# A change to a kernel

A Trainium2 kernel in raw Bass. Each change is traced through the code before it is run; then its result is given, and at the end why.

## The inputs

From the reference program:

~~~python
D_MODEL = 1024
BATCH = 1
SEQ = 256
DEPTH = 2
HEAD_DIM = 64
MIX_WIDTH = D_MODEL
MOBA_HEADS = 6
MLSTM_HEADS = 4
SWA_Q_HEADS = 6
SWA_KV_HEADS = 2
MOBA_WIDTH = MOBA_HEADS * HEAD_DIM
MLSTM_WIDTH = MLSTM_HEADS * HEAD_DIM
SWA_Q_WIDTH = SWA_Q_HEADS * HEAD_DIM
SWA_KV_WIDTH = SWA_KV_HEADS * HEAD_DIM
MOBA_BLOCK = 256
MOBA_TOPK = 3
MOBA_Q_CHUNK = 64
MLSTM_CHUNK = 64
CONV_WIDTH = 4
SWA_WINDOW = 128
ROPE_THETA = 10000.0
D_FF = 4 * D_MODEL
NORM_EPS = 1e-6
IN_SPLITS = (MOBA_WIDTH, MOBA_WIDTH, MOBA_WIDTH, SWA_Q_WIDTH, SWA_KV_WIDTH, SWA_KV_WIDTH, 2 * MLSTM_WIDTH, MLSTM_WIDTH, MLSTM_WIDTH, MLSTM_HEADS, MLSTM_HEADS)
IN_WIDTH = sum(IN_SPLITS)
GRID_W = 64
CTX_LEN = 256
N_Q_HEADS = 8
N_KV_HEADS = 2
GQA_GROUP = N_Q_HEADS // N_KV_HEADS
ATTN_WIDTH = N_Q_HEADS * HEAD_DIM
KV_WIDTH = N_KV_HEADS * HEAD_DIM
CONV_GROUPS = 4
CONV_WIDTH_2 = CONV_GROUPS * 64
CONV_K = 3
FOURIER_GROUPS = 4
FOURIER_GROUP_DIM = 64
N_BRANCHES = 3
D_FF_2 = 4 * D_MODEL
Q_BLOCK = 128
def setup_inputs(seed=0):
    out = dict(first_inputs(seed))
    for name, value in second_inputs(seed + 1).items():
        if name != "x":
            out[name + "_2"] = value
    return out
def setup_inputs(seed=0):
    import zlib
    import numpy as np
    out = dict(_drawn_inputs(seed))
    spreads = {}
    factors = {'conv_b': 4.109,
     'igate_b': 41.654,
     'mlstm_norm': 4.577,
     'moba_q_norm': 8.0,
     'moba_k_norm': 8.0,
     'swa_q_norm': 8.0,
     'swa_k_norm': 8.0,
     'swa_sinks': 3.645,
     'ctx_2': 8.0,
     'c_ctx_2': 3.045,
     'b_mod_2': 4.688,
     'g_norm1_2': 4.441,
     'g_norm2_2': 3.526,
     'g_q_2': 8.0,
     'g_k_2': 8.0}
    for name, (base, spread) in spreads.items():
        noise = np.random.default_rng([zlib.crc32(name.encode()), seed]).standard_normal(out[name].shape)
        drawn = base * np.exp(spread * noise) if base else spread * noise
        out[name] = __import__('jax').numpy.asarray(drawn.astype(out[name].dtype))
    for name, factor in factors.items():
        out[name] = (out[name] * factor).astype(out[name].dtype)
    return out
~~~

## The kernel

This version passes the check below. Parts that the changes do not touch are left out, as marked.

~~~python
from contextlib import ExitStack
import numpy as np
import concourse.bass as bass
from concourse import mybir
F32 = mybir.dt.float32
F32R = mybir.dt.float32r
ALU = mybir.AluOpType
ACT = mybir.ActivationFunctionType
AX_X = mybir.AxisListType.X
P = 128
D = 1024
KT = D // P
S = 256
NT = S // P
DEPTH = 2
DH = 64
FF = 4 * D
EPS = 1e-6
ISC = DH ** -0.5
# ... lines 20 to 32 left out
N_IN2 = B_G + 3 * D
QH, KVH = 8, 2
# ... lines 35 to 44 stand in the diff
N_F, N_Q, N_K, N_V = 0, 256, 768, 896
M_SH, M_SC, M_GT = (0, 24), (8, 32), (16, 40)
class Pass:
    def __init__(self, p):
# ... lines 49 to 55 stand in the diff
        self.src = 3 * DEPTH + 4 * p + mini
        self.norm = 2 * DEPTH + 2 * p + mini
        self.pow = 4 * DEPTH + 3 * p + 2 * mini
        self.mlp = DEPTH + p
# ... lines 60 to 104 left out
def build(nc, a, out):
    with ExitStack() as ctx:
        at = [16512]
        def sb(name, shape, dt=F32, where=None):
            size = 4 * int(np.prod(shape[1:]))
            offset = at[0] if where is None else where
            if where is None:
                at[0] += (size + 31) // 32 * 32
            return nc.alloc_sbuf_tensor_at(name, shape, dt, offset=offset)
        def sem(name):
            return ctx.enter_context(nc.semaphore(name))
        RAW = sb("RAW", [P, RAW_N, CW])
        HI = sb("HI", [P, HL_N, CW], F32R)
        LO = sb("LO", [P, HL_N, CW], F32R)
        X = sb("X", [P, NT, D])
        AH = sb("AH", [P, KT, S], F32R)
        AL = sb("AL", [P, KT, S], F32R)
        at_yn = at[0]
        YN = sb("YN", [P, NT, D])
        at_z = at[0]
# ... lines 125 to 132 left out
        PAR = sb("PAR", [P, 256])
        MOD = sb("MOD", [P, DEPTH, 48, 2])
        GN = sb("GN", [P, DEPTH, 4, DH])
        MN = sb("MN", [P, DEPTH, ML_H * DH])
        IFB = sb("IFB", [P, DEPTH, 2 * ML_H])
# ... lines 138 to 144 stand in the diff
        RS = sb("RS", [P, 64])
        NHALF = sb("NHALF", [P, 64])
# ... lines 147 to 177 left out
        DG = sb("DG", [P, NT, ML_H, P], F32, at_ptm)
        SG = sb("SG", [P, 4, S], F32, at_ptm)
# ... lines 180 to 186 stand in the diff
        A12 = sb("A12", [P, 2, 2, S], F32, at_yn)
        YA = sb("YA", [P, NT, 512], F32, at_yn + 4096)
        UB = sb("UB", [P, 3, 2, S], F32, at_pm)
        TM = sb("TM", [P, 2, 512], F32, at_pt)
# ... lines 191 to 193 left out
        CTX = sb("CTX", [P, NT, D])
# ... lines 195 to 198 left out
        GTB = sb("GTB", [P, D])
# ... lines 200 to 207 left out
        PS = ctx.enter_context(nc.psum_tensor("PS", [P, 8, 512], F32))
        s_cst = sem("constants_loaded")
        s_xin = sem("x_loaded")
        s_raw = [sem(f"raw_loaded_{i}") for i in range(RAW_N)]
        s_hi = sem("chunk_high_done")
        s_lo = sem("chunk_split_done")
# ... lines 214 to 222 stand in the diff
        s_cs = sem("silu_c")
        s_av = sem("act_chain")
# ... lines 225 to 228 left out
        s_src = sem("transpose_source")
        s_tp = sem("transposed")
        s_thi = sem("activation_high")
        s_tlo = sem("activation_low")
# ... lines 233 to 236 left out
        s_qtc = sem("qk_transposed_copied")
        s_s = sem("scores")
        s_sm = sem("scores_masked")
        s_nb = sem("row_max")
        s_e = sem("exp_done")
        s_pt = sem("probs_transposed")
        s_pe = sem("probs_copied")
        s_o = sem("head_output")
        s_oe = sem("head_output_copied")
# ... lines 246 to 275 left out
        s_scl = sem("norm_scales")
# ... lines 277 to 300 left out
        def tiled(w, l, r, kt, c, n):
            return w[l, r:r + kt * P, c:c + n].rearrange("(a p) n -> p a n", p=P)
        def mlp_chunks(up, down, l):
            for i in range(4):
# ... lines 305 to 307 left out
                for j in (2 * i, 2 * i + 1):
                    for h in range(2):
                        yield tiled(down, l, 512 * j, 4, 512 * h, 512), 4, 512
# ... lines 311 to 318 stand in the diff
            for c in (C_LQK, C_LQK + 256):
# ... lines 320 to 327 stand in the diff
        def chunks2(q):
# ... lines 329 to 334 stand in the diff
            yield tiled(w, l, 0, KT, B_K, 256), KT, 256
            for j in range(6):
                yield from halves(w, l, B_G + 512 * j)
            for name in ("w_conv_out_2", "w_four_out_2"):
# ... lines 339 to 349 stand in the diff
        @block.sync
        def _(sp):
            sp.dma_start(X[:, :, :], a["x"][0].rearrange("(t p) d -> p t d", p=P)).then_inc(s_xin, 16)
            def load(c, k, src, kt, n):
                sp.wait_ge(s_lo, c + 1)
# ... lines 355 to 375 stand in the diff
                    load(c, c, src, kt, n)
            sp.wait_ge(s_out, 16)
        @block.gpsimd
        def _(pool):
# ... lines 380 to 389 left out
            pool.wait_ge(s_src, 3 * DEPTH - 1)
# ... lines 391 to 399 left out
        def _(act):
            def cast(dst, src):
                return nc.scalar.copy(dst, src)
            chain = [0]
            def link(ins):
                chain[0] += 1
                ins.then_inc(s_av, 1)
                act.wait_ge(s_av, chain[0])
            n_cst = [0]
            def const(dst, src):
# ... lines 410 to 415 stand in the diff
            const(PR0[72:80, :], a["c_ctx_2"].rearrange("(k p) -> k p", p=P))
            const(PR0[80:112, :], a["conv_w"].rearrange("l j (k p) -> (l j k) p", p=P))
            const(PR0[112:120, :], a["conv_b"].rearrange("l (k p) -> (l k) p", p=P))
# ... lines 419 to 430 left out
            assert n_cst[0] == N_CONST
            act.wait_ge(s_par, 1)
            cast(PAR[:, 0:120], PS[:, 6, 0:120])
# ... lines 434 to 439 stand in the diff
                n = chunk_words(k)
                cast(HI[:, k % HL_N, 0:n], RAW[:, k % RAW_N, 0:n]).then_inc(s_hi, 1)
            def ahead(c):
                if c + SPLIT_LEAD < NCH:
                    split(c + SPLIT_LEAD, c + SPLIT_LEAD)
# ... lines 445 to 448 left out
            def high(n, scale=None, shift=None, steps=range(4)):
                for s in steps:
                    act.wait_ge(s_tp, n + s - steps[0] + 1)
                    dst = AH[:, 2 * s:2 * s + 2, :].rearrange("p a n -> p (a n)")
                    if scale is None:
                        cast(dst, PS[:, 6 + s % 2, :]).then_inc(s_thi, 1)
# ... lines 455 to 461 left out
                    cast(dst, TMP[:, s % 2, :]).then_inc(s_thi, 1)
            def copy_group(pair, c, dst, n):
                act.wait_ge(s_used, c + 1 + HL_N)
# ... lines 465 to 471 stand in the diff
                        if j < 4:
                            act.wait_ge(s_used, c + 8 * i + j + 1 + HL_N)
                            nc.scalar.activation(RL[:, j % 2, :], PS[:, 4 + (u + j) % 2, :], ACT.Relu).then_inc(s_rl, 1)
                            act.wait_ge(s_rl, 16 * q + 4 * i + j + 1)
                            nc.scalar.activation(HIDH[:, j // 2, 2 * (j % 2):2 * (j % 2) + 2, :].rearrange("p a n -> p (a n)"),
                                                 RL[:, j % 2, :], ACT.Square).then_inc(s_hh, 1)
# ... lines 478 to 490 stand in the diff
                        copy_group(k // 2 % 2, c0 + k, Z[:, :, 512 * (k // 2):512 * (k // 2) + 512], 512)
                    if k == 3:
                        act.wait_ge(s_gfree, g0 + 4)
                        nc.scalar.activation(QK[:, :, 0:12, :].rearrange("p t h d -> p t (h d)"),
                                             Z[:, :, 0:768], ACT.Square)
                    if k == 6:
                        copy_group(1, c0 + k, Z[:, :, 1536:1792], 256)
                        act.wait_ge(s_gfree, g0 + 6)
                        nc.scalar.activation(QK[:, :, 12:NQK, :].rearrange("p t h d -> p t (h d)"),
                                             Z[:, :, C_SQ:C_SV], ACT.Square).then_inc(s_sq, 1)
                    if k in (7, 8):
                        act.wait_ge(s_used, c0 + k + 1 + HL_N)
                        j = k - 7
                        cast(XP[:, 2 * j:2 * j + 2, 3:3 + S],
                             PS[:, 4 + j, :].rearrange("p (a n) -> p a n", a=2)).then_inc(s_ufree, 1)
                    if k == 10:
                        copy_group(0, c0 + k, Z[:, :, Z_LV:Z_GATE], 512)
                        act.wait_ge(s_gfree, g0 + 7)
# ... lines 509 to 526 left out
                def head_out(h):
                    act.wait_ge(s_o, h0 + h + 1 + 2)
                    col = DH * h if h < MOBA_H else DH * (h + ML_H)
                    cast(YN[:, :, col:col + DH],
                         PS[:, 4 + h % 2, 0:128].rearrange("p (t d) -> p t d", t=2)).then_inc(s_oe, 1)
# ... lines 532 to 548 left out
                for j in range(3):
                    last = cast(PTM[:, j, :, :].rearrange("p a n -> p (a n)"), PS[:, 3 + j, :])
                last.then_inc(s_mtc, 1)
                nc.scalar.activation(Z[:, :, Z_LO:Z_GATE], Z[:, :, Z_LO:Z_GATE], ACT.Sigmoid).then_inc(s_so, 1)
# ... lines 553 to 566 stand in the diff
            def keys_out(qk, j, ctx):
                act.wait_ge(s_qt2, j + 1)
                cast(KTB[:, :, S * ctx:S * ctx + S],
                     PS[:, 6, :].rearrange("p (a n) -> p a n", a=2)).then_inc(s_qc2, 1)
            def gate_rows(n):
                act.wait_ge(s_gt, n + 1)
# ... lines 573 to 579 stand in the diff
                    high(q.t - 4, *norm_scale(q, 0, 1))
                    ahead(c0 - 1)
                    copy_group(1, c0 - 1, ZN[:, :, N_K:1024], 256)
                    act.wait_ge(s_gfree, q.g + 2)
# ... lines 584 to 588 left out
                    cast(QK2[:, :, 11, :], QK2[:, :, 8, :]).then_inc(s_qw2, 1)
                    keys_out(q.qk - 1, 3 * (q.qk - 1), 1)
                else:
# ... lines 592 to 597 stand in the diff
                    if k < 3:
                        act.wait_ge(s_used, c0 + k + 1 + HL_N)
                        cast(UB[:, k, :, :].rearrange("p a n -> p (a n)"), PS[:, 4 + (q.u + k) % 2, :]).then_inc(s_ufree, 1)
# ... lines 601 to 604 left out
                    if k == 6:
                        copy_group(0, c0 + k, ZN[:, :, N_K:1024], 256)
                        act.wait_ge(s_gfree, g0 + 3 + 2)
# ... lines 608 to 614 left out
                    if k == 7:
                        act.wait_ge(s_fy, q.p + 1)
                        cast(YF[:, :, :].rearrange("p a n -> p (a n)"), PS[:, 6, :]).then_inc(s_fyc, 1)
                    if k >= 8 and k % 2 == 0:
                        j = k // 2 - 4
                        act.wait_ge(s_used, c0 + k + 1 + HL_N)
# ... lines 621 to 623 left out
                    if k == 9:
                        act.wait_ge(s_qk2, q.qk + 1)
                        cast(QK2[:, :, 10, :], QK2[:, :, 9, :])
                        cast(QK2[:, :, 11, :], QK2[:, :, 8, :]).then_inc(s_qw2, 1)
# ... lines 628 to 632 left out
                    for v in units(k):
# ... lines 634 to 640 left out
                        if v >= 4:
                            h, t = divmod(v - 4, 2)
                            act.wait_ge(s_o2, q.att + v - 4 + 1 + 2)
                            cast(YA[:, t, DH * h:DH * h + DH], PS[:, 2 + v % 2, 0:DH]).then_inc(s_oe2, 1)
                act.wait_ge(s_yc, q.p + 1)
                act.wait_ge(s_fyc, q.p + 1)
                act.wait_ge(s_used, c0 + 19 + HL_N)
                cast(AH[:, 0:2, :], YC[:, :, :])
                cast(AH[:, 2:4, :], YF[:, :, :]).then_inc(s_yh, 1)
                high(q.t + 4, steps=(2, 3))
# ... lines 651 to 664 stand in the diff
        @block.vector
        def _(dve):
            chain = [0]
            def link(ins):
                chain[0] += 1
# ... lines 670 to 684 stand in the diff
                tt(LO[:, k % HL_N, 0:n], RAW[:, k % RAW_N, 0:n], HI[:, k % HL_N, 0:n].bitcast(F32),
                   ALU.subtract).then_inc(s_lo, 1)
            def ahead(c):
                if c + SPLIT_LEAD < NCH:
                    split(c + SPLIT_LEAD, c + SPLIT_LEAD)
            def norm(n, m, src):
                dve.wait_ge(s_ss, n + 1)
                ts(MS[:, 0:2], SSQ[:, :], 1.0 / D, EPS, ALU.mult, ALU.add).then_inc(s_ms, 1)
# ... lines 693 to 695 left out
                last.then_inc(s_src, 1)
            def low(n, scaled, steps=range(4)):
                for s in steps:
                    dve.wait_ge(s_thi, n + s - steps[0] + 1)
                    full = TMP[:, s % 2, :] if scaled else PS[:, 6 + s % 2, :]
                    tt(AL[:, 2 * s:2 * s + 2, :].rearrange("p a n -> p (a n)"), full,
                       AH[:, 2 * s:2 * s + 2, :].rearrange("p a n -> p (a n)").bitcast(F32),
                       ALU.subtract).then_inc(s_tlo, 1)
            def add_group(c, half, res=X, gate=None, g=None):
                dve.wait_ge(s_used, c + 1 + HL_N)
                cols = slice(512 * half, 512 * half + 512)
                src = [PS[:, 2 * half + t, :] for t in range(NT)]
                if gate is not None:
                    dve.wait_ge(s_gfree, g + 2)
                    for t in range(NT):
                        last = tt(TM[:, t, :], src[t], gate[:, cols], ALU.mult)
                    link(last)
                    src = [TM[:, t, :] for t in range(NT)]
# ... lines 714 to 720 stand in the diff
                        if j < 4:
                            cols = 2 * (j % 2)
                            hid = HIDH[:, j // 2, cols:cols + 2, :].rearrange("p a n -> p (a n)")
                            dve.wait_ge(s_rl, 16 * q + 4 * i + j + 1)
                            stt(U2[:, j % 2, :], PS[:, 4 + (u + j) % 2, :], 0.0, RL[:, j % 2, :], ALU.max,
                                ALU.mult).then_inc(s_ufree, 1)
                            dve.wait_ge(s_ufree, u + 4 * i + j + 1 + 2)
# ... lines 728 to 741 stand in the diff
                    ahead(c0 + k)
                    if k == 7:
# ... lines 744 to 746 left out
                        ts(MS[:, 0:2 * NQK], MS[:, 0:2 * NQK], 1.0 / DH, EPS, ALU.mult, ALU.add).then_inc(s_ms, 1)
# ... lines 748 to 865 left out
                ts(MS[:, 0:8], MS[:, 0:8], 1.0 / DH, EPS, ALU.mult, ALU.add).then_inc(s_ms, 1)
                dve.wait_ge(s_rs, 4 * l + 3)
                link(tt(hm, hm, RS[:, 0:8].rearrange("p (t h) -> p t h", t=NT).unsqueeze(3)
                        .to_broadcast((P, NT, ML_H, DH)), ALU.mult))
# ... lines 870 to 897 stand in the diff
                w = NT * (10 - h1)
                link(nc.vector.tensor_reduce(MS[:, 0:w].rearrange("p (t h) -> p t h", t=NT), QK2[:, :, h1:10, :],
                                             AX_X, ALU.add))
                ts(MS[:, 0:w], MS[:, 0:w], 1.0 / DH, EPS, ALU.mult, ALU.add).then_inc(s_ms, 1)
            def head_norm(q, m, h1, signal):
# ... lines 903 to 912 left out
                last.then_inc(s_qk2, 1) if signal else link(last)
            def gate_diagonals(q, n, factor):
                gt = MOD[:, q.layer, M_GT[n]:M_GT[n] + 8, q.stream]
                last = stt(DGB[:, :, :], gt.unsqueeze(2).to_broadcast((P, 8, P)), factor,
# ... lines 917 to 924 stand in the diff
                    head_squares(q, q.qk - 1, 8)
# ... lines 926 to 931 stand in the diff
                        dve.wait_ge(s_ufree, q.u + 3 + 2)
                        link(tt(CXP[:, :, 1:1 + S], UB[:, 1, :, :], UB[:, 2, :, :], ALU.mult))
# ... lines 934 to 978 left out
                last.then_inc(s_src, 1)
                low(q.t + 4, False, (2, 3))
                for k in range(19, 23):
                    b, halfs = ((0, (0, 1)), (1, (0, 1)), (2, (0,)), (2, (1,)))[k - 19]
                    ahead(c0 + k)
                    for half in halfs:
                        if b < 2 and half == 0:
                            dve.wait_ge(s_bg, 2 * q.p + b + 1)
                        else:
                            dve.wait_ge(s_used, c0 + k + 1 + HL_N)
# ... lines 989 to 993 left out
                        last.then_inc(s_gfree, 1)
                        if b > 0:
                            dve.wait_ge(s_gfree, g0 + 9 + 2 * b + half + 1 + 2)
                            for t in range(NT):
                                last = tt(M2[:, t, cols], M2[:, t, cols], TM[:, t, :], ALU.add)
                            if b == 2 and half == 1:
                                last.then_inc(s_src, 1)
                            else:
                                link(last)
# ... lines 1003 to 1028 stand in the diff
                    pe.wait_ge(s_tlo, n + s + 1)
                    for k in range(2):
                        for t in range(NT):
# ... lines 1032 to 1038 stand in the diff
                hi = HI[:, k % HL_N, 0:kt * n].rearrange("p (a n) -> p a n", a=kt)
                lo = LO[:, k % HL_N, 0:kt * n].rearrange("p (a n) -> p a n", a=kt)
                return hi, lo
            def tokens_out(c, k, bank, kt, n, ah, al, first, last):
                arrived(c)
                hi, lo = slot(k, kt, n)
                for t in range(NT):
                    o = PS[:, bank + t, 0:n]
                    for j in range(kt):
                        th, tl = ah[:, j, 128 * t:128 * t + 128], al[:, j, 128 * t:128 * t + 128]
                        mm(o, th, hi[:, j, :], start=first and j == 0, stop=False)
                        mm(o, th, lo[:, j, :], start=False, stop=False)
                        ins = mm(o, tl, hi[:, j, :], start=False, stop=last and j == kt - 1)
                ins.then_inc(s_used, 1)
            def features_out(c, k, bank, ah, al):
                arrived(c)
                hi, lo = slot(k, KT, 256)
# ... lines 1056 to 1062 left out
                ins.then_inc(s_used, 1)
            def group(g, c, k, n=512):
                pe.wait_ge(s_gfree, g + 1)
                for h in range(2):
# ... lines 1067 to 1088 stand in the diff
                tokens_out(c0 + 6, 6, 2, KT, 256, AH, AL, True, True)
                for j in range(2):
                    pe.wait_ge(s_ufree, u0 + j + 1)
# ... lines 1092 to 1098 stand in the diff
                    for k in range(2 if j < 5 else 1):
                        for t in range(NT):
# ... lines 1101 to 1105 left out
                pe.wait_ge(s_qtc, 6 * l + 6 + 2)
                pe.wait_ge(s_gfree, g0 + 6 + 2)
                pe.wait_ge(s_ufree, u0 + 2 + 2)
                def scores(h):
# ... lines 1110 to 1116 left out
                    pe.wait_ge(s_sm, h0 + h + 1)
                    mm(PS[:, h % 2, 0:128], q[:, 0:128], k[:, 0:128], start=True, stop=True)
                    mm(PS[:, h % 2, 128:384], q[:, 128:256], k, start=True, stop=True).then_inc(s_s, 1)
                def turn(h):
                    pe.wait_ge(s_e, h0 + h + 1)
                    pe.wait_ge(s_pe, h0 + h + 1)
# ... lines 1123 to 1151 left out
                pe.wait_ge(s_oe, h0 + 12 + 2)
# ... lines 1153 to 1166 left out
                for h in range(ML_H):
                    o0, o1 = PS[:, 6, 65 * h:65 * h + 65], PS[:, 7, 65 * h:65 * h + 65]
                    mm(o0, PTM[:, 0, h, :], V65[:, 0, h, :], start=True, stop=True)
# ... lines 1170 to 1192 stand in the diff
                    for k in range(2):
                        for t in range(NT):
# ... lines 1195 to 1198 left out
            def gate_rows(n):
                pe.wait_ge(s_dgb, n + 1)
                for j in range(2):
                    last = mm(PS[:, 6 + j, :], ONES, DGB[:, 4 * j:4 * j + 4, :].rearrange("p k n -> p (k n)"),
# ... lines 1203 to 1217 stand in the diff
                pe.wait_ge(s_gfree, g0 + 1)
                tokens_out(c0 + 3, c0 + 3, 0, KT, 256, AH, AL, True, True)
                pe.wait_ge(s_gfree, g0 + 2)
                for h in range(2):
                    half_group(c0 + 4 + h, c0 + 4 + h, 1, h)
                pe.wait_ge(s_gfree, g0 + 3)
# ... lines 1224 to 1231 left out
                for k in range(7, 19):
                    if k % 2:
                        pe.wait_ge(s_gfree, g0 + 3 + (k - 7) // 2 + 2)
# ... lines 1235 to 1248 left out
                    for v in units(k):
# ... lines 1250 to 1263 left out
                        if v >= 4:
# ... lines 1265 to 1267 left out
                            for j in range(n // 128):
                                last = mm(PS[:, 2 + v % 2, 0:DH], PTS[:, v % 2, 128 * j:128 * j + 128],
# ... lines 1270 to 1276 stand in the diff
                    arrived(c)
                    hi, lo = slot(c, 2, D)
                    for half in range(2):
                        pe.wait_ge(s_gfree, g0 + 9 + 2 * b + half + (2 if b == 0 and half == 0 else 1))
# ... lines 1281 to 1287 left out
                        last.then_inc(s_used if half else s_bg, 1)
                for half in range(2):
# ... lines 1290 to 1306 stand in the diff
          "w_four_out_2", "w_attn_out_2", "w_o_2", "w_ff1_2", "w_ff2_2"]
def kernel(**inputs):
# ... lines 1309 to 1311 left out
    arrays, args = {}, {}
    for name in INPUTS:
        v = np.ascontiguousarray(inputs[name])
        arrays[f"in_{name}"] = v
        args[name] = nc.dram_tensor(f"in_{name}", v.shape, mybir.dt.from_np(v.dtype), kind="ExternalInput").ap()
# ... lines 1317 to 1322 stand in the diff
~~~

## The check

Each version is built for the chip and then run in the instruction-level simulator with its race detector on. The run must end, and the outputs must be finite and agree with the reference within bounds. A version can fail by a data race, a semaphore race, a deadlock, NaN or inf, wrong values, a read of memory that it has not written, or a refusal by the build. The simulator fills memory that was never written with NaN and refuses most reads of bytes that still belong to an earlier tile.

## Change 1, to the kernel above

~~~diff
--- before.py
+++ after.py
@@ -35,10 +35,11 @@
 RAW_N, HL_N = 2, 4
 CW = 2048
 SPLIT_LEAD = 3
-CH1 = 48
+MODC = 4
+CH1 = 60
 GR1 = 10
 UC1 = 18
-LAST1 = 11
+LAST1 = MODC + 11
 CH2 = 59
 GR2 = 19
 UC2 = 19
@@ -49,7 +50,12 @@
         self.p, self.layer, self.stream = p, (0, 0, 1)[p], (1, 0, 0)[p]
         mini = p == 2
         self.mini = mini
-        self.c = CH1 * DEPTH + CH2 * p + mini
+        self.c = CH1 * DEPTH + (CH2 + 3 * MODC) * p + mini
+        self.mod = 0 if mini else MODC
+        self.mg = 12 + 6 * p
+        m = self.mod
+        self.c_in, self.c_br, self.c_o, self.c_mlp = (self.c + m, self.c + m + 19, self.c + 2 * m + 23,
+                                                      self.c + 3 * m + 27)
         self.g = GR1 * DEPTH + GR2 * p + mini
         self.u = UC1 * DEPTH + UC2 * p
         self.t = 12 * DEPTH + 14 * p + 4 * mini
@@ -138,7 +144,10 @@
         SK = sb("SK", [P, DEPTH, SWA_H])
         NSK = sb("NSK", [P, DEPTH, SWA_H])
         GQ2 = sb("GQ2", [P, DEPTH, 2, DH])
-        CS = sb("CS", [P, KT, 2])
+        CS = sb("CS", [P, 2, KT])
+        C4 = sb("C4", [P, KT, 4], F32R)
+        ROWS = sb("ROWS", [P, 512])
+        SEL = sb("SEL", [4, 2])
         SGC = sb("SGC", [P, 16])
         SSQ = sb("SSQ", [P, 2])
         MS = sb("MS", [P, 64])
@@ -180,7 +189,6 @@
         SO = sb("SO", [P, NT, ML_H * DH], F32, at_ptm)
         HIDH = sb("HIDH", [P, 2, 4, S], F32R, at_z)
         HIDL = sb("HIDL", [P, 2, 4, S], F32R, at_z + 8192)
-        WM = sb("WM", [P, 2, CW], F32, at_z + 16384)
         GA = sb("GA", [P, NT, 3 * D], F32, at_z)
         ZN = sb("ZN", [P, NT, 1024], F32, at_z + 24576)
         M2 = sb("M2", [P, NT, D], F32, at_z + 24576)
@@ -214,9 +222,11 @@
         s_used = sem("chunk_used")
         s_gfree = sem("group_evacuated")
         s_ufree = sem("ubank_evacuated")
-        s_mod = [sem(f"wmod_loaded_{i}") for i in range(2)]
-        s_modu = sem("wmod_used")
+        s_mrow = sem("mod_rows_copied")
+        s_mcol = sem("mod_columns")
         s_modc = sem("mod_copied")
+        s_c4 = sem("silu_c_split")
+        s_sel = sem("selector_loaded")
         s_init = sem("pool_constants")
         s_par = sem("params_transposed")
         s_parc = sem("params_copied")
@@ -311,8 +321,12 @@
         def halves(w, l, c):
             for h in range(2):
                 yield tiled(w, l, 512 * h, 4, c, 512), 4, 512
+        def mod_chunks(l, g):
+            for j in (g, g + 1):
+                yield from halves(a["w_mod_2"], l, 512 * j)
         def chunks1(l):
             w = a["w_in"]
+            yield from mod_chunks(0, 6 * l)
             for c in (0, 512, 1024):
                 yield from halves(w, l, c)
             yield tiled(w, l, 0, KT, 1536, 256), KT, 256
@@ -320,8 +334,10 @@
                 yield tiled(w, l, 0, KT, c, 256), KT, 256
             yield from halves(w, l, C_LV)
             yield tiled(w, l, 0, KT, C_GATE, 8), KT, 8
+            yield from mod_chunks(0, 6 * l + 2)
             for c in (0, 512):
                 yield from halves(a["w_out"], l, c)
+            yield from mod_chunks(0, 6 * l + 4)
             yield from mlp_chunks(a["w_up"], a["w_down"], l)
         def chunk_words(k):
             return KT * 8 if k < CH1 * DEPTH and k % CH1 == LAST1 else CW
@@ -329,6 +345,8 @@
             w, l = a["w_in_2"], q.layer
             if q.mini:
                 yield tiled(w, l, 0, KT, B_K, 256), KT, 256
+            if q.mod:
+                yield from mod_chunks(1, 6 * q.p)
             for c in (0, 256, 512, B_F):
                 yield tiled(w, l, 0, KT, c, 256), KT, 256
             yield from halves(w, l, B_Q)
@@ -339,11 +357,15 @@
                 yield tiled(a[name], l, 0, 2, 0, D), 2, D
             for j in range(2):
                 yield tiled(a["w_attn_out_2"], l, 0, 4, 512 * j, 512), 4, 512
+            if q.mod:
+                yield from mod_chunks(1, 6 * q.p + 2)
             for j in range(2):
                 yield from halves(a["w_o_2"], l, 512 * j)
+            if q.mod:
+                yield from mod_chunks(1, 6 * q.p + 4)
             yield from mlp_chunks(a["w_ff1_2"], a["w_ff2_2"], l)
-        NCH = CH1 * DEPTH + CH2 * 3 + 1
         LP = PASSES[-1]
+        NCH = LP.c + CH2
         def units(k):
             return range(2 * (k - 10), 2 * (k - 10) + (4 if k == 18 else 2)) if k >= 10 else ()
         block = ctx.enter_context(nc.Block())
@@ -355,21 +377,11 @@
                 dst = RAW[:, k % RAW_N, 0:kt * n].rearrange("p (a n) -> p a n", a=kt)
                 sp.dma_start(dst, src).then_inc(s_raw[k % RAW_N], 16)
             for l in range(DEPTH):
-                m = 0
                 for k, (src, kt, n) in enumerate(chunks1(l)):
                     load(CH1 * l + k, k, src, kt, n)
-                    if l == DEPTH - 1 and k == 16:
+                    if l == DEPTH - 1 and k == 24:
                         sp.wait_ge(s_src, 3 * l + 2)
                         sp.dma_start(CTX[:, :, :], a["ctx_2"][0].rearrange("(t p) d -> p t d", p=P)).then_inc(s_ctx, 16)
-                    if k >= 16:
-                        i, j = divmod(k - 16, 8)
-                        if j in (1, 3, 4, 5, 6, 7):
-                            if m == 0:
-                                sp.wait_ge(s_src, 3 * l + 2)
-                            sp.wait_ge(s_modu, 24 * l + m + 1)
-                            sp.dma_start(WM[:, m % 2, :].rearrange("p (a n) -> p a n", a=KT),
-                                         tiled(a["w_mod_2"], l, 0, KT, 256 * m, 256)).then_inc(s_mod[m % 2], 16)
-                            m += 1
             for q in PASSES:
                 for k, (src, kt, n) in enumerate(chunks2(q)):
                     c = q.c - q.mini + k
@@ -410,6 +422,7 @@
                 act.dma_start(dst, src).then_inc(s_cst, 16)
                 n_cst[0] += 1
             const(CT[:, :], a["constants"])
+            const(SEL[:, :], a["selector"])
             for name, row, n in (("ln1", 0, 16), ("ln2", 16, 16), ("g_norm1_2", 32, 16), ("g_norm2_2", 48, 16)):
                 const(PR0[row:row + n, :], a[name].rearrange("l (k p) -> (l k) p", p=P))
             const(PR0[64:72, :], a["c_2"].rearrange("l (k p) -> (l k) p", p=P))
@@ -434,6 +447,8 @@
             cast(PAR[:, 128:236], PS[:, 7, 0:108]).then_inc(s_parc, 1)
             act.wait_ge(s_parc, 1)
             nc.scalar.activation(SGC[:, :], PAR[:, 64:80], ACT.Sigmoid).then_inc(s_cs, 1)
+            act.wait_ge(s_cs, 2)
+            cast(C4[:, :, 0:2], CS[:, :, :].rearrange("p s k -> p k s")).then_inc(s_c4, 1)
             def split(c, k):
                 act.wait_ge(s_raw[k % RAW_N], 16 * (c // RAW_N + 1))
                 act.wait_ge(s_used, c + 1)
@@ -465,7 +480,15 @@
                 for t in range(NT):
                     last = cast(dst[:, t, :], PS[:, 2 * pair + t, 0:n])
                 last.then_inc(s_gfree, 1)
-            def mlp(q, c, u, ahead):
+            def modulation(g, c):
+                for j in range(MODC):
+                    ahead(c + j)
+                    if j % 2:
+                        act.wait_ge(s_used, c + j + 1 + HL_N)
+                        if g + j // 2 > 0:
+                            act.wait_ge(s_mcol, g + j // 2)
+                        cast(ROWS[0:4, :], PS[0:4, 4 + j // 2, :]).then_inc(s_mrow, 1)
+            def mlp(q, c, u):
                 for i in range(4):
                     for j in range(8):
                         ahead(c + 8 * i + j)
@@ -478,13 +501,14 @@
             for c in range(SPLIT_LEAD):
                 split(c, c)
             for l in range(DEPTH):
-                c0, g0, u0, t0, h0 = CH1 * l, GR1 * l, UC1 * l, 3 * l, 12 * l
+                c0, g0, u0, t0, h0 = CH1 * l + MODC, GR1 * l, UC1 * l, 3 * l, 12 * l
                 if l == 0:
                     act.wait_ge(s_xin, 16)
                 else:
                     act.wait_ge(s_gfree, g0 + 2)
                 sum_squares(X)
                 high(4 * t0, lambda k: PAR[:, 8 * l + k:8 * l + k + 1])
+                modulation(6 * l, c0 - MODC)
                 for k in range(12):
                     ahead(c0 + k)
                     if k in (1, 3, 5):
@@ -553,14 +577,15 @@
                 act.wait_ge(s_h, l + 1)
                 nc.scalar.activation(CV[:, 0:2, :], HM[:, :, :], ACT.Square).then_inc(s_hsq, 1)
                 high(4 * t0 + 4)
+                modulation(6 * l + 2, c0 + 12)
                 for k in range(12, 16):
-                    ahead(c0 + k)
+                    ahead(c0 + MODC + k)
                 act.wait_ge(s_gfree, g0 + 8 + 2)
                 sum_squares(X)
                 high(4 * t0 + 8, lambda k: PAR[:, 16 + 8 * l + k:17 + 8 * l + k])
-                mlp(l, c0 + 16, u0 + 2, ahead)
+                modulation(6 * l + 4, c0 + MODC + 16)
+                mlp(l, c0 + 2 * MODC + 16, u0 + 2)
             act.wait_ge(s_ctx, 16)
-            act.wait_ge(s_scl, 1)
             def norm_scale(q, n, stream):
                 return (lambda k: SCL[:, q.layer, n, k, stream:stream + 1],
                         lambda k: MOD[:, q.layer, M_SH[n] + k, stream:stream + 1])
@@ -573,7 +598,8 @@
                 cast(GTB[:, 0:512], PS[:, 6, :])
                 cast(GTB[:, 512:1024], PS[:, 7, :]).then_inc(s_gtc, 1)
             for q in PASSES:
-                c0, g0, R = q.c, q.g, CTX if q.stream else X
+                c0, g0, R = q.c_in, q.g, CTX if q.stream else X
+                act.wait_ge(s_scl, q.layer + 1)
                 if q.mini:
                     act.wait_ge(s_gfree, q.g - 1 + 2)
                     sum_squares(CTX)
@@ -592,6 +618,8 @@
                     act.wait_ge(s_gfree, q.g + 2)
                 sum_squares(R)
                 high(q.t, *norm_scale(q, 0, q.stream))
+                if q.mod:
+                    modulation(q.mg, q.c)
                 qt0 = 3 * q.p + (1 if q.mini else 0)
                 for k in range(19):
                     ahead(c0 + k)
@@ -651,14 +679,18 @@
                 for k in range(19, 23):
                     ahead(c0 + k)
                 high(q.t + 6)
+                if q.mod:
+                    modulation(q.mg + 2, q.c_br + 4)
                 gate_rows(2 * q.p)
-                for k in range(23, 27):
-                    ahead(c0 + k)
+                for k in range(4):
+                    ahead(q.c_o + k)
                 act.wait_ge(s_gfree, g0 + 17 + 2)
                 sum_squares(R)
                 high(q.t + 10, *norm_scale(q, 1, q.stream))
+                if q.mod:
+                    modulation(q.mg + 4, q.c_o + 4)
                 gate_rows(2 * q.p + 1)
-                mlp(q.mlp, c0 + 27, q.u + 3, ahead)
+                mlp(q.mlp, q.c_mlp, q.u + 3)
             act.wait_ge(s_gfree, LP.g + GR2 + 2)
             act.dma_start(out[0].rearrange("(t p) d -> p t d", p=P), X[:, :, :]).then_inc(s_out, 16)
             act.wait_ge(s_out, 16)
@@ -670,15 +702,16 @@
                 ins.then_inc(s_dv, 1)
                 dve.wait_ge(s_dv, chain[0])
             tt, ts, stt = nc.vector.tensor_tensor, nc.vector.tensor_scalar, nc.vector.scalar_tensor_tensor
-            for s, n in ((s_lo, RAW_N), (s_used, HL_N), (s_gfree, 2), (s_ufree, 2), (s_tlo, 2), (s_modu, 2),
-                         (s_modc, 1), (s_qtc, 2), (s_sm, 2), (s_pt, 2), (s_pe, 2), (s_o, 2), (s_oe, 2),
+            for s, n in ((s_lo, RAW_N), (s_used, HL_N), (s_gfree, 2), (s_ufree, 2), (s_tlo, 2), (s_qtc, 2), (s_sm, 2), (s_pt, 2), (s_pe, 2), (s_o, 2), (s_oe, 2),
                          (s_qc2, 2), (s_e2, 2), (s_t2, 2), (s_p2, 2), (s_o2, 2), (s_oe2, 2)):
                 dve.sem_inc(s, n)
             dve.wait_ge(s_cst, 16 * N_CONST)
             link(ts(NSK[:, :, :], SK[:, :, :], -1.0, None, ALU.mult))
             dve.wait_ge(s_cs, 1)
-            tt(CS[:, :, :].rearrange("p k s -> p s k"), PAR[:, 64:80].rearrange("p (s k) -> p s k", s=2),
-               SGC[:, :].rearrange("p (s k) -> p s k", s=2), ALU.mult).then_inc(s_cs, 1)
+            tt(CS[:, :, :].rearrange("p s k -> p (s k)"), PAR[:, 64:80], SGC[:, :], ALU.mult).then_inc(s_cs, 1)
+            dve.wait_ge(s_c4, 1)
+            tt(C4[:, :, 2:4], CS[:, :, :].rearrange("p s k -> p k s"), C4[:, :, 0:2].bitcast(F32),
+               ALU.subtract).then_inc(s_c4, 1)
             def split(c, k):
                 dve.wait_ge(s_hi, c + 1)
                 n = chunk_words(k)
@@ -714,7 +747,16 @@
                 for t in range(NT):
                     last = tt(res[:, t, cols], src[t], res[:, t, cols], ALU.add)
                 last.then_inc(s_gfree, 1)
-            def mlp(q, c, u, modulation=None):
+            def modulation(l, g, c):
+                for j in range(MODC):
+                    ahead(c + j)
+                for j in (g, g + 1):
+                    dve.wait_ge(s_mcol, j + 1)
+                    k = 4 * (j % 12)
+                    tt(MOD[:, l, k:k + 4, :], PS[:, 4 + j % 2, 0:8].rearrange("p (c s) -> p c s", s=2),
+                       PAR[:, 128 + 48 * l + k:132 + 48 * l + k].unsqueeze(2).to_broadcast((P, 4, 2)),
+                       ALU.add).then_inc(s_modc, 1)
+            def mlp(q, c, u):
                 for i in range(4):
                     for j in range(8):
                         ahead(c + 8 * i + j)
@@ -728,14 +770,13 @@
                             dve.wait_ge(s_hh, 16 * q + 4 * i + j + 1)
                             tt(HIDL[:, j // 2, cols:cols + 2, :].rearrange("p a n -> p (a n)"),
                                U2[:, j % 2, :], hid.bitcast(F32), ALU.subtract).then_inc(s_hl, 1)
-                    if modulation is not None:
-                        modulation(i)
             for c in range(SPLIT_LEAD):
                 split(c, c)
             for l in range(DEPTH):
-                c0, g0, u0, t0, h0 = CH1 * l, GR1 * l, UC1 * l, 3 * l, 12 * l
+                c0, g0, u0, t0, h0 = CH1 * l + MODC, GR1 * l, UC1 * l, 3 * l, 12 * l
                 norm(2 * l, 4 * l, X)
                 low(4 * t0, True)
+                modulation(0, 6 * l, c0 - MODC)
                 runs = ((QK[:, :, 0:12, :], Z[:, :, 0:768]), (QK[:, :, 12:NQK, :], Z[:, :, C_SQ:C_SV]))
                 runs = [(q, z.rearrange("p t (h d) -> p t h d", d=DH)) for q, z in runs]
                 for k in range(12):
@@ -870,28 +911,25 @@
                 tt(YN[:, :, MOBA_H * DH:(MOBA_H + ML_H) * DH], HM[:, :, :],
                    MN[:, l:l + 1, :].to_broadcast((P, NT, ML_H * DH)), ALU.mult).then_inc(s_src, 1)
                 low(4 * t0 + 4, False)
+                modulation(0, 6 * l + 2, c0 + 12)
                 for k in range(12, 16):
-                    ahead(c0 + k)
+                    ahead(c0 + MODC + k)
                     if k % 2:
-                        add_group(c0 + k, (k - 12) // 2)
+                        add_group(c0 + MODC + k, (k - 12) // 2)
                 norm(2 * l + 1, 4 * l + 3, X)
                 low(4 * t0 + 8, True)
-                def modulation(i):
-                    dve.wait_ge(s_modu, 24 * l + 6 * i + 6 + 2)
-                    tt(MOD[:, l, 12 * i:12 * i + 12, :], PS[:, 6, 0:24].rearrange("p (c s) -> p c s", s=2),
-                       PAR[:, 128 + 48 * l + 12 * i:140 + 48 * l + 12 * i].unsqueeze(2).to_broadcast((P, 12, 2)),
-                       ALU.add).then_inc(s_modc, 1)
-                mlp(l, c0 + 16, u0 + 2, modulation)
+                modulation(0, 6 * l + 4, c0 + MODC + 16)
+                mlp(l, c0 + 2 * MODC + 16, u0 + 2)
                 for half in range(2):
-                    add_group(c0 + 46 + half, half)
-            dve.wait_ge(s_modc, 4 * DEPTH + 1)
-            for l in range(DEPTH):
+                    add_group(c0 + 2 * MODC + 46 + half, half)
+            def norm_scales(l):
+                dve.wait_ge(s_modc, 12 * l + 12)
                 for n in range(2):
                     g = PAR[:, 32 + 16 * n + 8 * l:40 + 16 * n + 8 * l].unsqueeze(2).to_broadcast((P, KT, 2))
                     stt(SCL[:, l, n, :, :], MOD[:, l, M_SC[n]:M_SC[n] + 8, :], 1.0, g, ALU.add, ALU.mult)
-                last = ts(GQ2[:, l, 0, :], GQ2[:, l, 0, :], ISC, None, ALU.mult)
-            link(last)
-            nc.vector.engine_nop().then_inc(s_scl, 1)
+                ts(GQ2[:, l, 0, :], GQ2[:, l, 0, :], ISC, None, ALU.mult).then_inc(s_scl, 1)
+                dve.wait_ge(s_scl, l + 1)
+            norm_scales(0)
             dve.wait_ge(s_pad, 1)
             def head_squares(q, n, h1):
                 dve.wait_ge(s_sq2, n + 1)
@@ -917,8 +955,9 @@
                            IDM.unsqueeze(1).to_broadcast((P, 8, P)), ALU.mult, ALU.mult)
                 last.then_inc(s_dgb, 1)
             for q in PASSES:
-                c0, g0, R = q.c, q.g, CTX if q.stream else X
+                c0, g0, R = q.c_in, q.g, CTX if q.stream else X
                 if q.mini:
+                    norm_scales(1)
                     norm(q.norm - 1, q.pow - 2, CTX)
                     low(q.t - 4, True)
                     ahead(c0 - 1)
@@ -926,6 +965,8 @@
                     head_norm(q, q.pow - 1, 8, True)
                 norm(q.norm, q.pow, R)
                 low(q.t, True)
+                if q.mod:
+                    modulation(1, q.mg, q.c)
                 for k in range(19):
                     ahead(c0 + k)
                     if k == 3:
@@ -1003,26 +1044,30 @@
                 dve.wait_ge(s_src, q.src + 3)
                 gate_diagonals(q, 0, 0.5)
                 low(q.t + 6, False)
+                if q.mod:
+                    modulation(1, q.mg + 2, q.c_br + 4)
                 dve.wait_ge(s_gtc, 2 * q.p + 1)
-                for k in range(23, 27):
-                    ahead(c0 + k)
-                    if k % 2 == 0:
-                        add_group(c0 + k, (k - 23) // 2, R, GTB, g0 + 15 + (k - 23) // 2)
+                for k in range(4):
+                    ahead(q.c_o + k)
+                    if k % 2:
+                        add_group(q.c_o + k, k // 2, R, GTB, g0 + 15 + k // 2)
                 norm(q.norm + 1, q.pow + 2, R)
                 dve.wait_ge(s_gfree, g0 + 17 + 2)
                 gate_diagonals(q, 1, 1.0)
                 low(q.t + 10, True)
-                mlp(q.mlp, c0 + 27, q.u + 3)
+                if q.mod:
+                    modulation(1, q.mg + 4, q.c_o + 4)
+                mlp(q.mlp, q.c_mlp, q.u + 3)
                 dve.wait_ge(s_gtc, 2 * q.p + 2)
                 for half in range(2):
-                    add_group(c0 + 57 + half, half, R, GTB, g0 + 17 + half)
+                    add_group(q.c_mlp + 30 + half, half, R, GTB, g0 + 17 + half)
         @block.tensor
         def _(pe):
             mm = nc.tensor.matmul
             pe.wait_ge(s_cst, 16 * N_CONST)
             nc.tensor.transpose(PS[:, 6, 0:120], PR0[0:120, :], IDM[0:120, 0:120])
             nc.tensor.transpose(PS[:, 7, 0:108], PR1[0:108, :], IDM[0:108, 0:108]).then_inc(s_par, 1)
-            pe.wait_ge(s_cs, 2)
+            pe.wait_ge(s_c4, 2)
             def transposes(source, n, src, steps=range(4)):
                 pe.wait_ge(s_src, source + 1)
                 for s in range(len(steps)):
@@ -1032,7 +1077,9 @@
                             last = nc.tensor.transpose(PS[:, 6 + s % 2, 256 * k + 128 * t:256 * k + 128 * t + 128],
                                                        src[:, t, 128 * (2 * s + k):128 * (2 * s + k) + 128], IDM)
                     last.then_inc(s_tp, 1)
-                pe.wait_ge(s_tlo, n + len(steps) + 2)
+                return n + len(steps)
+            def split_done(steps):
+                pe.wait_ge(s_tlo, steps + 2)
             def arrived(c):
                 pe.wait_ge(s_lo, c + 1 + RAW_N)
             def slot(k, kt, n):
@@ -1067,22 +1114,38 @@
                     half_group(c + h, k + h, g % 2, h, n)
             def half_group(c, k, pair, h, n=512):
                 tokens_out(c, k, 2 * pair, 4, n, AH[:, 4 * h:4 * h + 4, :], AL[:, 4 * h:4 * h + 4, :], h == 0, h == 1)
-            def mlp(q, c, u, modulation=lambda i, m: None):
+            def modulation(g, c, u, ts):
+                pe.wait_ge(s_ufree, u + 2)
+                for j in range(MODC):
+                    arrived(c + j)
+                    hi, lo = slot(c + j, 4, 512)
+                    for k in range(4):
+                        w, o = C4[:, 4 * (j % 2) + k, :], PS[0:4, 4 + j // 2, :]
+                        mm(o, w, hi[:, k, :], start=j % 2 == 0 and k == 0, stop=False)
+                        last = mm(o, w, lo[:, k, :], start=False, stop=j % 2 == 1 and k == 3)
+                    last.then_inc(s_used, 1)
+                for j in range(2):
+                    pe.wait_ge(s_mrow, g + j + 1)
+                    for k in range(4):
+                        last = mm(PS[:, 4 + j, 2 * k:2 * k + 2], ROWS[0:4, 128 * k:128 * k + 128], SEL[:, :],
+                                  start=True, stop=True)
+                    last.then_inc(s_mcol, 1)
+                split_done(ts)
+                pe.wait_ge(s_modc, g + 2)
+            def mlp(q, c, u):
                 for i in range(4):
                     for j in range(4):
                         pe.wait_ge(s_ufree, u + 4 * i + j + 1)
                         features_out(c + 8 * i + j, c + 8 * i + j, 4 + (u + j) % 2, AH, AL)
-                        if j % 2:
-                            modulation(i, j // 2)
                     for j in range(4):
                         b = j // 2
                         pe.wait_ge(s_hl, 16 * q + 4 * i + 2 * b + 2)
                         tokens_out(c + 8 * i + 4 + j, c + 8 * i + 4 + j, 2 * (j % 2), 4, 512, HIDH[:, b, :, :],
                                    HIDL[:, b, :, :], i == 0 and b == 0, i == 3 and b == 1)
-                        modulation(i, 2 + j)
             for l in range(DEPTH):
-                c0, g0, u0, t0, h0 = CH1 * l, GR1 * l, UC1 * l, 3 * l, 12 * l
-                transposes(t0, 4 * t0, YN)
+                c0, g0, u0, t0, h0 = CH1 * l + MODC, GR1 * l, UC1 * l, 3 * l, 12 * l
+                ts = transposes(t0, 4 * t0, YN)
+                modulation(6 * l, c0 - MODC, u0, ts)
                 for j in range(3):
                     group(g0 + j, c0 + 2 * j, 2 * j)
                 pe.wait_ge(s_gfree, g0 + 4)
@@ -1092,7 +1155,7 @@
                     features_out(c0 + 7 + j, 7 + j, 4 + j, AH, AL)
                 group(g0 + 4, c0 + 9, 9)
                 pe.wait_ge(s_gfree, g0 + 6)
-                tokens_out(c0 + LAST1, LAST1, 2, KT, 8, AH, AL, True, True)
+                tokens_out(c0 + 11, 11, 2, KT, 8, AH, AL, True, True)
                 pe.wait_ge(s_qsw, l + 1)
                 for j in range(6):
                     pe.wait_ge(s_qtc, 6 * l + j + 1)
@@ -1170,23 +1233,14 @@
                     mm(o1, PTM[:, 1, h, :], V65[:, 0, h, :], start=True, stop=False)
                     last = mm(o1, PTM[:, 2, h, :], V65[:, 1, h, :], start=False, stop=True)
                 last.then_inc(s_mo, 1)
-                transposes(t0 + 1, 4 * t0 + 4, YN)
+                ts = transposes(t0 + 1, 4 * t0 + 4, YN)
+                modulation(6 * l + 2, c0 + 12, u0 + 2, ts)
                 for j in range(2):
-                    group(g0 + 6 + j, c0 + 12 + 2 * j, 12 + 2 * j)
-                transposes(t0 + 2, 4 * t0 + 8, YN)
+                    group(g0 + 6 + j, c0 + MODC + 12 + 2 * j, 12 + 2 * j)
+                ts = transposes(t0 + 2, 4 * t0 + 8, YN)
+                modulation(6 * l + 4, c0 + MODC + 16, u0 + 2, ts)
                 pe.wait_ge(s_gfree, g0 + 8 + 2)
-                def modulation(i, m):
-                    if m == 0:
-                        pe.wait_ge(s_modc, 4 * l + i + 1)
-                    pe.wait_ge(s_mod[m % 2], 16 * (12 * l + 3 * i + m // 2 + 1))
-                    w = WM[:, m % 2, :].rearrange("p (a n) -> p a n", a=KT)
-                    for b in range(2):
-                        o = 4 * m + 2 * b
-                        for k in range(KT):
-                            last = mm(PS[:, 6, o:o + 2], w[:, k, 128 * b:128 * b + 128], CS[:, k, :],
-                                      start=k == 0, stop=k == KT - 1)
-                    last.then_inc(s_modu, 1)
-                mlp(l, c0 + 16, u0 + 2, modulation)
+                mlp(l, c0 + 2 * MODC + 16, u0 + 2)
             def turn_heads(n, steps):
                 for j, (h, bank) in enumerate(steps):
                     pe.wait_ge(s_qc2, n + j + (2 if len(steps) == 1 or j == 2 else 1))
@@ -1203,15 +1257,18 @@
                               start=True, stop=True)
                 last.then_inc(s_gt, 1)
             for q in PASSES:
-                c0, g0 = q.c, q.g
+                c0, g0 = q.c_in, q.g
                 qt0 = 3 * q.p + (1 if q.mini else 0)
                 if q.mini:
-                    transposes(q.src - 1, q.t - 4, YN)
+                    split_done(transposes(q.src - 1, q.t - 4, YN))
                     pe.wait_ge(s_gfree, g0 - 1 + 2)
                     tokens_out(c0 - 1, c0 - 1, 2, KT, 256, AH, AL, True, True)
                     pe.wait_ge(s_qw2, q.qk)
                     turn_heads(qt0 - 1, ((8, 6),))
-                transposes(q.src, q.t, YN)
+                ts = transposes(q.src, q.t, YN)
+                if q.mod:
+                    modulation(q.mg, q.c, q.u, ts)
+                split_done(ts)
                 for k in range(3):
                     pe.wait_ge(s_ufree, q.u + k + 1)
                     features_out(c0 + k, c0 + k, 4 + (q.u + k) % 2, AH, AL)
@@ -1270,7 +1327,7 @@
                                           VB[:, j + 2 * q.stream, DH * (h // 4):DH * (h // 4) + DH],
                                           start=j == 0, stop=j == n // 128 - 1)
                             last.then_inc(s_o2, 1)
-                transposes(q.src + 1, q.t + 4, YA, (2, 3))
+                split_done(transposes(q.src + 1, q.t + 4, YA, (2, 3)))
                 pe.wait_ge(s_yl, q.p + 1)
                 for b in range(2):
                     c = c0 + 19 + b
@@ -1290,17 +1347,23 @@
                     pe.wait_ge(s_gfree, g0 + 13 + half + 1)
                     c = c0 + 21 + half
                     tokens_out(c, c, 2 * half, 4, 512, AH[:, 4:8, :], AL[:, 4:8, :], True, True)
-                transposes(q.src + 2, q.t + 6, M2)
+                ts = transposes(q.src + 2, q.t + 6, M2)
+                if q.mod:
+                    modulation(q.mg + 2, q.c_br + 4, q.u + 3, ts)
+                split_done(ts)
                 gate_rows(2 * q.p)
                 for half in range(2):
                     pe.wait_ge(s_gfree, g0 + 15 + half + 1)
                     for h in range(2):
-                        half_group(c0 + 23 + 2 * half + h, c0 + 23 + 2 * half + h, half, h)
-                transposes(q.src + 3, q.t + 10, YN)
+                        half_group(q.c_o + 2 * half + h, q.c_o + 2 * half + h, half, h)
+                ts = transposes(q.src + 3, q.t + 10, YN)
+                if q.mod:
+                    modulation(q.mg + 4, q.c_o + 4, q.u + 3, ts)
+                split_done(ts)
                 gate_rows(2 * q.p + 1)
                 pe.wait_ge(s_gfree, g0 + 17 + 2)
-                mlp(q.mlp, c0 + 27, q.u + 3)
-N_CONST = 21
+                mlp(q.mlp, q.c_mlp, q.u + 3)
+N_CONST = 22
 INPUTS = ["x", "ln1", "w_in", "conv_w", "conv_b", "igate_b", "fgate_b", "mlstm_norm", "moba_q_norm", "moba_k_norm",
           "swa_q_norm", "swa_k_norm", "swa_sinks", "w_out", "ln2", "w_up", "w_down", "c_2", "ctx_2", "c_ctx_2",
           "w_mod_2", "b_mod_2", "g_norm1_2", "g_norm2_2", "w_in_2", "w_conv_2", "g_q_2", "g_k_2", "w_conv_out_2",
@@ -1317,6 +1380,9 @@
     table = shape_constants()
     arrays["constants"] = table
     args["constants"] = nc.dram_tensor("constants", table.shape, F32, kind="ExternalInput").ap()
+    pairs = np.tile(np.eye(2, dtype=np.float32), (2, 1))
+    arrays["selector"] = pairs
+    args["selector"] = nc.dram_tensor("selector", pairs.shape, F32, kind="ExternalInput").ap()
     out = nc.dram_tensor("out", (1, S, D), F32, kind="ExternalOutput").ap()
     build(nc, args, out)
     return run_bass_kernel_spmd(nc, [arrays], core_ids=[0]).results[0]["out"]
~~~

### Trace

1. The diff in order.
 - Constants: `MODC = 4`, `CH1` 48→60, `LAST1 = MODC + 11`; `Pass` gains `c_in`, `c_br`, `c_o`, `c_mlp`, `mod`, `mg`.
 - SBUF: `CS` becomes [P,2,KT]; `C4`, `ROWS`, `SEL` are new; `WM` is removed.
 - Semaphores: `s_mod`, `s_modu` go; `s_mrow`, `s_mcol`, `s_c4`, `s_sel` come.
 - Chunk generators yield w_mod_2 chunks through the RAW/HI/LO ring; the sync loop drops the WM loads.
 - Scalar: SEL load, C4 high part, `modulation` copying PS[0:4, 4..5] to ROWS.
 - Vector: C4 low part, `modulation` into MOD, `norm_scales(l)`.
 - Tensor: `transposes` returns a count, `split_done`, `modulation` on banks 4 and 5.
 - Host: `selector`, `N_CONST = 22`.

2. Chunk counts. chunks1 yields 4 + 6 + 1 (1536) + 2 (C_LQK) + 2 (C_LV) + 1 (gate) = 16, so the gate chunk is index 15 = `LAST1`. Then 4 + 4 + 4 + 32 = 44, total 60 = `CH1`. Code positions in layer 0: c0 = 4, the branch modulation at c0+12 = 16, w_out at c0+4+12 = 20, modulation at c0+4+16 = 24, mlp at c0+8+16 = 28, ending at 59. The last add_group uses c0+8+46+1 = 59. These agree.

3. chunks2 for a full pass: 4 + 4 + 2 + 1 + 12 + 2 = 25 follows if the 59-chunk body is 4+2+1+12+2+2 = 23 before w_o. With modulation: c_in = c+4, w_attn_out ends at c_in+22; modulation at c_br+4 = c+27; c_o = c+31; 4 w_o chunks to c+34; modulation at c_o+4 = c+35; c_mlp = c+39, and 32 chunks end at c+70. The next base is c+71 = CH2 + 12. Pass 2 has mod 0 and base 120+142+1 = 263, so c_o = c+23 and c_mlp = c+27. NCH = LP.c + 59 covers it. The gate-row order is unchanged.

4. Does `if k % 2` with index k over range(4) match the old `k % 2 == 0` over 23..26? Old 24 and 26 gave halves 0 and 1. New k=1 gives k//2=0, k=3 gives 1. The chunk is q.c_o+k, again the second of each pair. Closed.

5. Is each chunk's slot index consistent? `slot(k)` takes k modulo HL_N. In layer code `group(g0+j, c0+2j, 2j)` passes k = 2j while the chunk is 4+2j; HL_N = 4 and MODC = 4, so residues agree. CH1 = 60 is 0 mod 4, so layer 1 agrees too. `tokens_out(c0 + 11, 11,...)` is chunk 15 mod 4 = 3 = 11 mod 4. `chunk_words` tests k % 60 == 15 for c < 120. The sync load passes local k for layers; RAW_N = 2, 60 is even. Closed by arithmetic.

6. Split lead. `ahead(c)` splits c+3, needing `s_used >= c+3+1`, pre-increment 4, so chunk c-1 used. In scalar `modulation`, j=0 `ahead(c)` awaits chunk c-1; j=3 awaits chunk c+2. Tensor issues chunk c..c+3 before any wait on `s_mrow`. Scalar at j=1 copies bank 4 after `s_used >= c+1+1+4`, chunk c+1 used. Closed.
 RAW: load of chunk c+3 needs `s_lo` of chunk c+1; independent of this code.

7. Does the moved tlo wait break the AL/AH fence? In layer modulation, matmuls use C4, the ring slots, ROWS and SEL, not AH or AL, and `split_done(ts)` sits before the real matmuls. But the scalar and vector orders matter: scalar does `high(...)` first, then modulation; vector does `low` first. `high` needs `s_tp`, issued by tensor before. TMP/PS 6,7 rotation in `transposes` keeps its own waits (partly omitted). Tensor modulation awaits chunk c splits, issued three ahead earlier. Chunk c+3 is split in `ahead(c)` after high/low, which need only transposes. No cycle.

8. ROWS. Scalar writes ROWS for g, signals `s_mrow`; for the next needs `s_mcol >= g+j//2`. First g=0: skipped. j=3 (g=0): waits `s_mcol >= 1`. Tensor reaches the `s_mrow` wait only after all four chunks: chunk c+3 must be split. Scalar's j=3 does `ahead(c+3)` before the wait; chunk c+3 was split at j=0. Vector's splits run through all `ahead` before waiting on `s_mcol`: `ahead(c+3)` there splits c+6, needing HI of c+6, which scalar issues in its own `ahead(c+3)`, before its wait. That needs RAW c+6, loaded after `s_lo` of c+4, done earlier. No cycle. At next g, `s_mcol >= g` is the previous count; counts run 2 per call, g = 0,2,4,6,... and second-pass mg = 12, 18. Two passes ×6 + 12 = 24. Matches.

9. Selector matmul. ROWS[0:4, 128] stationary is [K=4, M=128]; SEL [4,2] is moving, float32 both. C4 columns: 0,1 are high of streams, 2,3 low. eye(2) tiled twice sums row s and row s+2. For the low columns, the product includes hi and lo weights: more exact. Output [128,2] at 2k gives feature 512g'+128k+p, MOD index 4j+k. `mod_chunks(l, g)` yields pairs (g, g+1) of 512 columns, each halves of K 512: weights `C4[:, 4*(j%2)+k]`. Matches.
 For layer 0: `mod_chunks(0, 6l)`, `mod_chunks(0, 6l + 2)` and `mod_chunks(0, 6l + 4)` give j = 0..5 with l=0 and j = 6..11 with l=1, all of layer 0's 12 groups. Vector's `modulation(0, 6l, ...)` writes k = 4*(j%12). Second program: mod_chunks(1, 6p) for p=0,1: j 0..11; vector g = mg = 12+6p, j%12 = 0..11, l=1. Good. Bias PAR[128+48l+k] as before.

10. Bank 4/5 conflicts. Selector j=0 writes PS[:,4,0:8] after `s_mrow >= g+1`, so the scalar read of bank 4 is complete. Bank 5 likewise. But does scalar's copy of bank 4 at j=1 collide with tensor writes to bank 5? Different banks. Vector reads PS[:, 4 + j%2] after `s_mcol >= j+1`; g is even so j%2 matches. Tensor awaits `s_modc >= g+2` before leaving. Before entry: `s_ufree >= u+2`, pre-increment 2, so all u units evacuated. Layer start: u0 with prior layer total 18 = UC1: full. Branch: u0+2, where banks 4/5 also served head outputs.

11. At the branch, `pe.wait_ge(s_oe, h0 + 12 + 2)` precedes, so scalar's head reads of banks 4/5 are finished. The mLSTM PTM copies read PS[:, 3+j] = 3,4,5; scalar signals `s_mtc`, and the PTM matmuls depend on PTM contents. The transposes also wait `s_src` from vector, which reads the mLSTM results. Closed.
 In the pass: q.u + 3 at c_br+4. Units use banks 2+v%2 for outputs, and scores' banks are in omitted lines; `s_oe2` covers output. The following branch products and `high` steps come after them. UC2 = 19 = 3+16, so q.u for the next pass is total. At pass 0, q.u = 36, both layers complete.

12. Is the use of banks 0 to 3 in the branches (c0+19, 20: two chunks × two halves) evacuated? Those groups go through `s_gfree` and M2, and M2 is `s_src` for transposes; vector's final add follows in order and the transposes wait on it. Its reads are complete by then, whatever the bank.

13. Is `MOD` ready before use? `norm_scales(0)` awaits `s_modc >= 12` then increments `s_scl` to 1; scalar awaits `q.layer+1`. Pass 0 has layer 0? `self.p, self.layer, self.stream = p, (0, 0, 1)[p], (1, 0, 0)[p]`: yes, pass 2 alone is layer 1. In pass 2 `norm_scales(1)` awaits 24, reached in pass 1. The `if q.mini` block runs it before `norm`. GQ2 layer 1 is scaled there, before head_norm. Scalar's wait at pass 2 precedes `sum_squares(CTX)`; vector's norm_scales does not need it. No cycle. SCL within layer 0: two stt writes (n=0,1) then ts carries the increment. Does the increment on the last `ts` cover the stt writes? Vector is strict FIFO; the old code used `link(last)` likewise, then an `engine_nop` for the signal. The nop is dropped, and `dve.wait_ge(s_scl, l+1)` is added. First MOD read by stt is after `s_modc`, so the same-engine read is fenced.

14. `s_scl` readers: is any other reader of SCL or MOD by gate_diagonals fine? Vector itself wrote MOD and has waited `s_modc >= 12`. For pass 0, later MOD writes go to layer 1, disjoint.

15. C4: scalar waits `s_cs >= 2`, writes [0:2]; `s_c4` 1; vector writes [2:4] after `s_c4 >= 1`, having written CS itself. Vector reads CS written by its own previous instruction, and the wait on `s_c4` follows `s_cs` 2, so it is transitively complete. Tensor waits 2. C4 is F32R, the low part rounded on write. `s_cs` has increments from scalar (1) and vector (2), ordered by waits.
 The F32R matmul has stationary [P,4] and moving [P,512]: M=4, legal. The start flag for bank 4 is at j%2==0, k=0; bank 4 on quadrant 0. Selector matmuls each use start=True on one bank, disjoint columns, single-shot: clearing bits loses nothing.

16. Space: C4 adds 128 B, ROWS 2048 B, SEL 32 B: 2.2 KiB, after `CS` in the map. WM stood at at_z+16384 to 32768; M2 reaches at_z+32768 there, so no extent moved. The total involves omitted lines. Is the removed WM fence relevant? Its `s_src >= 3l+2` guarded only WM. CTX load at k == 24 waits `s_src 3l+2`; loading chunk 24 needs `s_lo` 25-2, i.e. chunk 22, which precedes the norm. The sync wait blocks loads of 25+ until src 3l+2, issued after attention: src index t0+1 is the branch source, reached with chunks through 18 split, fine. Old position k=16 was the first mlp chunk; source 3l+2 is signalled by mlstm YN, so CTX's overlay is as free as before.

17. `s_sel` is unused. N_CONST 22 = 21+1. The riskiest new access is the reuse of banks 4/5 at the branch; it is closed by `s_oe` and the `s_src` chain. Another residual is the 2.2 KiB of space. The forecast is a pass.

Verdict before the run: it passes the check (chance of passing: 77 in 100).

### Result

The version passed the check.

## Why change 1 passed

A near version deadlocked:

~~~text
DeadlockException: Deadlock detected!
simulate(): machine quiescent with 64 timeline(s) still parked — deadlock:
  core 0 I-176: parked on SemWait { wait: SyncWait { sync_type: semaphore, id: 105, ant_name: Some("chunk_split_done"), wait_mode: sem_ge_imm, wait_value: Some(22), wait_reg: None }, receive_overhead_ns: 0 }
  core 0 I-3310: parked on SemWait { wait: SyncWait { sync_type: semaphore, id: 132, ant_name: Some("scores"), wait_mode: sem_ge_imm, wait_value: Some(1), wait_reg: None }, receive_overhead_ns: 11 }
[cut]
~~~

From that version to this one:

~~~diff
--- before.py
+++ after.py
@@ -680,7 +680,7 @@
                     ahead(c0 + k)
                 high(q.t + 6)
-                gate_rows(2 * q.p)
                 if q.mod:
                     modulation(q.mg + 2, q.c_br + 4)
+                gate_rows(2 * q.p)
                 for k in range(4):
                     ahead(q.c_o + k)
@@ -688,7 +688,7 @@
                 sum_squares(R)
                 high(q.t + 10, *norm_scale(q, 1, q.stream))
-                gate_rows(2 * q.p + 1)
                 if q.mod:
                     modulation(q.mg + 4, q.c_o + 4)
+                gate_rows(2 * q.p + 1)
                 mlp(q.mlp, q.c_mlp, q.u + 3)
             act.wait_ge(s_gfree, LP.g + GR2 + 2)
@@ -1156,5 +1156,5 @@
                 group(g0 + 4, c0 + 9, 9)
                 pe.wait_ge(s_gfree, g0 + 6)
-                tokens_out(c0 + LAST1, LAST1, 2, KT, 8, AH, AL, True, True)
+                tokens_out(c0 + 11, 11, 2, KT, 8, AH, AL, True, True)
                 pe.wait_ge(s_qsw, l + 1)
                 for j in range(6):
~~~

Two places could most easily have hung, and both hold.

First, the gate chunk. `c0` now already contains `MODC` and `LAST1` is 15, so the passing text writes `tokens_out(c0 + 11, 11, ...)`: chunk 15, and `arrived(15)` waits for 15+1+2 = 18. The near version wrote `c0 + LAST1`, chunk 19, so `pe.wait_ge(s_lo, c + 1 + RAW_N)` waits for 22, the value in the message. Before attention the last `ahead(c0 + k)`, at k = 11, splits chunk 18, and `s_lo` stops at 2+19 = 21. Chunk 19 is split only in the modulation after attention, whose score matmuls tensor never issues. The second parked wait, `scores` at 1, fits.

Second, the passes. Tensor runs `modulation` before `gate_rows`, and scalar here keeps the same order. Scalar calling `gate_rows` first would wait for `s_gt` while tensor needs chunk c+3, which scalar splits only in `modulation`. That hang is not run, because layer 0 stops earlier.

The rule, from the code: an engine may wait only for splits and rows that the others issue without needing its later work.

On a chip. No chip run of this version is shown, and a pass in the simulator leaves that open.

The trace in hindsight. The forecast was right, but its reasons cover the deciding places only partly. Step 2 put the gate chunk at 15, and step 5 matched chunk 15 with slot 3. Neither counted its arrival wait of 18 against the 21 reachable before attention.

Step 3 is false in "4 + 4 + 2 + 1 + 12 + 2 = 25": it leaves out the two w_attn_out chunks. The first modulation and the branch chunks number 4+23 = 27, and with the second modulation 31 chunks stand before w_o, which agrees with its later c_o = c+31. Its base 263 and `c_mlp` are right. Its "The gate-row order is unchanged" was asserted with no comparison of scalar and tensor order around the new `modulation`, the second place that could hang.

Steps 7, 11 and 12 rest partly on left-out lines. The result settles their simulator ordering and the space doubt of step 16.

To carry over. When chunks are inserted into a shared ring, compute each consumer's arrival value, not only its slot, against the last split issued before it; and compare the order of the new blocks with neighbouring handshakes on every engine.
